# A change to a kernel

A Trainium2 kernel in Tile. Each change is traced through the code before it is run; then its result is given, and at the end why.

## The inputs

From the reference program:

~~~python
D_MODEL = 1024
BATCH = 1
SEQ = 256
DEPTH = 2
CHUNK = 64
Q_BLOCK = 128
N_GROUPS = 4
GROUP_WIDTH = D_MODEL // N_GROUPS
D_MIX = N_GROUPS * GROUP_WIDTH
HEAD_DIM = 64
N_HEADS_G = GROUP_WIDTH // HEAD_DIM
DIFF_D = HEAD_DIM // 2
Q_LORA = 256
KV_LORA = 128
QK_NOPE = 64
QK_ROPE = 32
V_HEAD = HEAD_DIM
ROPE_THETA = 10000.0
IDX_HEADS = 8
IDX_DIM = 32
TOPK_MAX = 256
BAND_CHUNKS = 8
REL_CLIP = 128
D_FF = 2816
N_EXPERTS = 8
TOP_K = 2
D_FF_EXPERT = 3584
N_DENSE = (DEPTH + 1) // 2
N_MOE = DEPTH // 2
EPS = 1e-6
IN_LAYOUT = (
    ('a_q', N_HEADS_G * 2 * DIFF_D), ('a_k', N_HEADS_G * 2 * DIFF_D), ('a_v', N_HEADS_G * 2 * DIFF_D),
    ('b_qd', Q_LORA), ('b_kvd', KV_LORA), ('b_kr', QK_ROPE),
    ('c_q', GROUP_WIDTH), ('c_k', GROUP_WIDTH), ('c_v', GROUP_WIDTH),
    ('c_qi', IDX_HEADS * IDX_DIM), ('c_ki', IDX_DIM), ('c_wi', IDX_HEADS),
    ('d_q', GROUP_WIDTH), ('d_k', GROUP_WIDTH), ('d_v', GROUP_WIDTH),
)
_drawn_inputs = setup_inputs
def setup_inputs(seed: int = 0) -> dict:
    key = jax.random.key(seed)
    ks = jax.random.split(key, 24)
    h = N_HEADS_G
    def nrm(k, shape, fan_in, s=1.0):
        return jax.random.normal(k, shape, jnp.float32) * (s * fan_in ** -0.5)
    def gain(k, shape):
        return 1.0 + 0.1 * jax.random.normal(k, shape, jnp.float32)
    return {
        'x': jax.random.normal(ks[0], (BATCH, SEQ, D_MODEL), jnp.float32),
        'c': jax.random.normal(ks[1], (BATCH, D_MODEL), jnp.float32),
        'ada_w': nrm(ks[2], (DEPTH, D_MODEL, 6 * D_MODEL), D_MODEL, 0.5),
        'ada_b': 0.02 * jax.random.normal(ks[3], (DEPTH, 6 * D_MODEL), jnp.float32),
        'mix_norm_g': gain(ks[4], (DEPTH, D_MODEL)),
        'ffn_norm_g': gain(ks[5], (DEPTH, D_MODEL)),
        'w_in': nrm(ks[6], (DEPTH, D_MODEL, D_IN), D_MODEL),
        'w_out': nrm(ks[7], (DEPTH, D_MIX, D_MODEL), D_MIX),
        'diff_lambda': 0.1 * jax.random.normal(ks[8], (DEPTH, 4, DIFF_D), jnp.float32),
        'diff_norm_g': gain(ks[9], (DEPTH, 2 * DIFF_D)),
        'mla_q_norm_g': gain(ks[10], (DEPTH, Q_LORA)),
        'mla_kv_norm_g': gain(ks[11], (DEPTH, KV_LORA)),
        'mla_w_uq': nrm(ks[12], (DEPTH, Q_LORA, h * (QK_NOPE + QK_ROPE)), Q_LORA),
        'mla_w_ukv': nrm(ks[13], (DEPTH, KV_LORA, h * (QK_NOPE + V_HEAD)), KV_LORA),
        'band_rel_bias': 0.2 * jax.random.normal(ks[14], (DEPTH, h, 2 * REL_CLIP + 1), jnp.float32),
        'ffn_w1': nrm(ks[15], (N_DENSE, D_MODEL, D_FF), D_MODEL),
        'ffn_w3': nrm(ks[16], (N_DENSE, D_MODEL, D_FF), D_MODEL),
        'ffn_w2': nrm(ks[17], (N_DENSE, D_FF, D_MODEL), D_FF),
        'moe_router': nrm(ks[18], (N_MOE, D_MODEL, N_EXPERTS), D_MODEL),
        'moe_w1': nrm(ks[19], (N_MOE, N_EXPERTS, D_MODEL, D_FF_EXPERT), D_MODEL),
        'moe_w3': nrm(ks[20], (N_MOE, N_EXPERTS, D_MODEL, D_FF_EXPERT), D_MODEL),
        'moe_w2': nrm(ks[21], (N_MOE, N_EXPERTS, D_FF_EXPERT, D_MODEL), D_FF_EXPERT),
        'final_norm_g': gain(ks[22], (D_MODEL,)),
    }
def setup_inputs(seed=0):
    import zlib
    import numpy as np
    out = dict(_drawn_inputs(seed))
    spreads = {}
    factors = {'diff_lambda': 3.77, 'mla_q_norm_g': 8.0, 'mla_kv_norm_g': 3.902, 'band_rel_bias': 3.832}
    for name, (base, spread) in spreads.items():
        noise = np.random.default_rng([zlib.crc32(name.encode()), seed]).standard_normal(out[name].shape)
        drawn = base * np.exp(spread * noise) if base else spread * noise
        out[name] = __import__('jax').numpy.asarray(drawn.astype(out[name].dtype))
    for name, factor in factors.items():
        out[name] = (out[name] * factor).astype(out[name].dtype)
    return out
~~~

## The kernel

This version passes the check below. Parts that the changes do not touch are left out, as marked.

~~~python
import math
from contextlib import ExitStack
import numpy as np
import concourse.bass as bass
import concourse.tile as tile
from concourse import mybir
from concourse._compat import with_exitstack
F32 = mybir.dt.float32
F32R = mybir.dt.float32r
BF = mybir.dt.bfloat16
I32 = mybir.dt.int32
U32 = mybir.dt.uint32
AF = mybir.ActivationFunctionType
ALU = mybir.AluOpType
AX = mybir.AxisListType
PSUM = bass.MemoryType.PSUM
P = 128
T = 256
D = 1024
KC = 8
# ... lines 21 to 23 left out
NE = 8
# ... lines 25 to 27 left out
S_C, S_MG, S_FG, S_AB, S_QG, S_KG, S_DG, N_S = 0, 8, 24, 40, 136, 140, 142, 144
C_TRI, C_IOTA, C_ALIBI, C_MASK, C_ROPE, N_C = 0, 128, 256, 1280, 1536, 1792
@with_exitstack
def trunk(ctx, tc, I, out):
    nc = tc.nc
    pe, act, dve, pool = nc.tensor, nc.scalar, nc.vector, nc.gpsimd
    const = ctx.enter_context(tc.tile_pool(name="const", bufs=1))
    ring = ctx.enter_context(tc.tile_pool(name="ring", bufs=NRAW))
    half = ctx.enter_context(tc.tile_pool(name="half", bufs=NHALF))
    main = ctx.enter_context(tc.tile_pool(name="main", bufs=1))
    ps = ctx.enter_context(tc.tile_pool(name="ps", bufs=1, space=PSUM))
    def bank(tag):
        return ps.tile([P, 512], F32, name=tag, tag=tag, bufs={"pj": 4, "sc": 2, "tp": 2}[tag])
    act.preload_act_table_set("natural_log_exp_and_others")
    def load(src, a, b):
        raw = ring.tile([P, 2048], F32, name="raw")
        v = raw[:, :a * b].rearrange("p (a b) -> p a b", a=a)
        nc.sync.dma_start(v, src)
        return v
    class Split:
        def __init__(self, v, a, b):
            self.per = max(1, 1024 // b)
            self.parts = []
            for k in range(0, a, self.per):
                n = min(self.per, a - k)
                hi = half.tile([P, 1024], F32R, name="hi")[:, :n * b].rearrange("p (a b) -> p a b", a=n)
                lo = half.tile([P, 1024], F32R, name="lo")[:, :n * b].rearrange("p (a b) -> p a b", a=n)
                act.copy(hi, v[:, k:k + n])
                dve.tensor_sub(lo, v[:, k:k + n], hi.bitcast(F32))
                self.parts.append((hi, lo))
        def __call__(self, k, c0, c1):
            hi, lo = self.parts[k // self.per]
            return hi[:, k % self.per, c0:c1], lo[:, k % self.per, c0:c1]
    def load_split(src, a, b):
        return Split(load(src, a, b), a, b)
    def rows(w, r0, nk, c0, c1):
        return w[r0:r0 + nk * P, c0:c1].rearrange("(k p) n -> p k n", p=P)
    class Acc:
        def __init__(self, tag):
            self.t = bank(tag)
            self.first = True
        def mm(self, o, lhsT, rhs, stop=False):
            pe.matmul(o, lhsT, rhs, start=self.first, stop=stop, skip_group_check=True)
            self.first = False
        def mm3(self, o, s, m, stop=False):
            self.mm(o, s[0], m[0])
            self.mm(o, s[0], m[1])
            self.mm(o, s[1], m[0], stop)
    def put_split(hi, lo, src):
        act.copy(hi, src)
        dve.tensor_sub(lo, src, hi.bitcast(F32))
    sm = const.tile([P, N_S], F32)
    nc.sync.dma_start(sm, I["small"])
    ident = const.tile([P, P], F32)
    nc.sync.dma_start(ident, I["ident"])
    x_raw = load(I["x"].rearrange("b (t p) d -> p (b t) d", p=P), 2, D)
    cz = const.tile([P, KC, 64], F32)
    dve.memset(cz, 0.0)
    sg = const.tile([P, KC], F32)
    act.activation(sg, sm[:, S_C:S_C + 8], AF.Exp, scale=-1.0)
    dve.tensor_scalar_add(sg, sg, 1.0)
    dve.reciprocal(sg, sg)
    dve.tensor_mul(cz[:, :, 32], sm[:, S_C:S_C + 8], sg)
    epst = const.tile([P, 1], F32)
# ... lines 92 to 97 stand in the diff
    class Ada:
        def __init__(self, l, m0, m1):
            self.l, self.m0, self.m1 = l, m0, m1
            self.todo = [(m, kh) for m in range(m0, m1) for kh in range(2)]
            self.acc = None
        def step(self):
            l, m0, m1 = self.l, self.m0, self.m1
            first = self.acc is None
            if first:
                self.acc = bank("pj")
            m, kh = self.todo.pop(0)
            w = load(rows(I["ada_w"][l], kh * 512, 4, m * 512, m * 512 + 512), 4, 512)
            for r in range(4):
                pe.matmul(self.acc[32 * r:32 * r + 32, :], cz[:, kh * 4 + r, 32 - (m - m0):64 - (m - m0)],
                          w[:, r, :], start=first, stop=not self.todo, skip_group_check=True,
                          tile_position=(0, 32 * r))
# ... lines 114 to 116 left out
            e = main.tile([P, 512], F32, name="rs")
# ... lines 118 to 133 left out
    def mod(l, i):
        return mods[l].rearrange("p m j -> p (m j)")[:, 8 * i:8 * i + 8]
    xT = const.tile([P, KC, T], F32)
    for t in range(2):
        for g in range(2):
            b = bank("tp").rearrange("p (k f) -> p k f", k=4)
            for k in range(4):
                pe.transpose(b[:, k], x_raw[:, t, (4 * g + k) * P:(4 * g + k + 1) * P], ident)
            dve.tensor_copy(xT[:, 4 * g:4 * g + 4, t * P:(t + 1) * P], b)
    def rsqrt_bcast(o, ms, n, f=1.0):
        u = main.tile([P, 2 * T], F32, name="rs")
        y, w = u[:, :n], u[:, T:T + n]
# ... lines 146 to 171 stand in the diff
            t = main.tile([P, T], F32, name="hn_t", bufs=2) if dst is None else dst[:, k]
            dve.tensor_mul(t, xT[:, k], rstd)
            yield t
    def modulate(l, gcol, ish, isc, ts, keep=None):
        A = main.tile([P, 8], F32, name="modA", bufs=2)
        dve.scalar_tensor_tensor(A, mod(l, isc), 1.0, sm[:, gcol:gcol + 8], op0=ALU.add, op1=ALU.mult)
        B = mod(l, ish)
        hi = main.tile([P, KC, T], F32R, name="hnh") if keep is None else None
# ... lines 180 to 193 stand in the diff
    xn = list(scaled(st.rstd(), xn))
    first = Ada(0, 0, 4)
    while first.todo:
        first.step()
    C = {}
    def constants_in():
        cst = load(I["cst"].rearrange("p (a n) -> p a n", a=1), 1, N_C)[:, 0]
        alibi = const.tile([P, 4, T], BF)
        dve.tensor_copy(alibi.rearrange("p h s -> p (h s)"), cst[:, C_ALIBI:C_ALIBI + 1024])
        mask = const.tile([P, T], F32)
        dve.tensor_copy(mask, cst[:, C_MASK:C_MASK + T])
        rope = const.tile([P, T], F32)
# ... lines 206 to 208 left out
        iota = const.tile([P, P], F32)
# ... lines 210 to 213 left out
    def mixer(l, wk, ts):
# ... lines 215 to 240 left out
        oTh = main.tile([P, KC, T], F32R, name="oTh")
        oTl = main.tile([P, KC, T], F32R, name="oTl")
        def attend(g, qk, ncomp, bias, v, rowed=False, extra=None, coef=None, post=None):
            for qt in range(2):
                n = P * (qt + 1)
                off = P if qt == 0 else 0
                sums = wk.tile([P, 8], F32, name="sums", bufs=2)
                probs = [None] * ncomp
# ... lines 249 to 252 left out
                for banks in turns:
                    accs = []
                    for js in banks:
                        acc = Acc("sc")
# ... lines 257 to 260 left out
                    for i in range(len(banks[0])):
                        for (acc, s), js in zip(accs, banks):
                            qk(acc, s[:, i], qt, js[i], n)
                    for (acc, s), js in zip(accs, banks):
# ... lines 265 to 267 left out
                        for i, j in enumerate(js):
                            dve.tensor_tensor_reduce(pr[:, i], s[:, i], bias(qt, j, off, n), scale=-1.0, scalar=-LOWEST,
                                                     op0=ALU.add, op1=ALU.min, accum_out=nm[:, i:i + 1])
                        for i, j in enumerate(js):
                            act.activation(pr[:, i], pr[:, i], AF.Exp, scale=-1.0, bias=nm[:, i:i + 1],
                                           accum_out=sums[:, j:j + 1])
                            probs[j] = pr[:, i]
# ... lines 275 to 289 stand in the diff
                    for h in range(4):
                        pe.transpose(b[:, h], probs[h][:, sb * P:sb * P + P], ident)
# ... lines 292 to 317 stand in the diff
                acc.mm(o, q[r:r + 64, h // 2, qt * P:qt * P + P], k[r:r + 64, h // 2, :n], True)
            return f
        def pair(c0, names, scale=1.0):
            aq, ak = Acc("pj"), Acc("pj")
            project(c0, c0 + 512, 4, [(aq, half2(aq)[:, 0], "fm", 0), (aq, half2(aq)[:, 1], "fm", 128),
                                      (ak, half2(ak)[:, 0], "fm", 256), (ak, half2(ak)[:, 1], "fm", 384)])
            k = wk.tile([P, 2, T], F32, name=names[1])
# ... lines 325 to 328 left out
            act.activation(q, half2(aq), AF.Copy, scale=scale)
# ... lines 330 to 338 left out
        def masked(qt, j, off, n):
# ... lines 340 to 358 left out
        dg = wk.tile([P, 1], F32, name="dg")
        dve.tensor_scalar_mul(dg, sm[:, S_DG + l:S_DG + l + 1], 1.0 - lam_init)
        sk = Acc("pj")
        raw = ring.tile([P, 2048], F32, name="raw")[:, :KC * 72].rearrange("p (k n) -> p k n", k=KC)
        nc.sync.dma_start(raw[:, :, :40], rows(w_in, 0, KC, 2208, 2248))
        nc.sync.dma_start(raw[:, :, 40:], rows(w_in, 0, KC, 1152, 1184))
        for k0 in range(0, KC, 4):
            w2_ = []
            for n in ("hi", "lo"):
                w2_.append(half.tile([P, 1024], F32R, name=n)[:, :512].rearrange("p (k n) -> p k n", k=4))
# ... lines 369 to 387 left out
        def indexer():
            for qt in range(2):
# ... lines 390 to 403 left out
                for i in range(8):
                    m8 = wk.tile([P, 8], F32, name="m8", bufs=2)
# ... lines 406 to 410 left out
        def group_c():
            cq, ck = pair(1184, ("cq", "ck"), 0.125)
            def slopes(acc, s, qt, js, off, n):
                acc.mm(s, ident_b, alibi[:, js.start:4:js.step, off:off + n])
            return lambda: attend(2, qk64(cq, ck), 4, lambda qt, j, off, n: sel[qt], cv, rowed=True, extra=slopes)
        def group_d():
            dq, dk = pair(2248, ("dq", "dk"), 0.125)
            adv = Acc("pj")
            project(2760, 3016, 8, [(adv, half2(adv)[:, 0], "tm0", 0), (adv, half2(adv)[:, 1], "tm1", 0)])
            vd = v_out("vd", adv)
            return lambda: attend(3, qk64(dq, dk), 4, lambda qt, j, off, n: rel[:, j, off:off + n], vd, rowed=True)
        def group_b():
            va, aqd = mixed(512, "va")
            qd = wk.tile([P, 2, T], F32, name="qd")
            act.copy(qd, half2(aqd))
            ab = Acc("pj")
            project(1024, 1152, 8, [(ab, half2(ab)[:, 0], "fm", 0)])
            kvd = wk.tile([P, 1, T], F32, name="kvd")
            act.copy(kvd, half2(ab)[:, 0:1])
            qnh = wk.tile([P, 2, T], F32R, name="qnh")
            qnl = wk.tile([P, 2, T], F32R, name="qnl")
            kvh = wk.tile([P, 1, T], F32R, name="kvh")
            kvl = wk.tile([P, 1, T], F32R, name="kvl")
# ... lines 434 to 440 stand in the diff
                for k in range(nk):
# ... lines 442 to 447 stand in the diff
            for k in range(2):
                w4 = wq_raw[:, k].rearrange("p (h n) -> p h n", h=4)
                for (o0, o1), (s0, s1) in (((0, 96), (0, 96)), ((96, 112), (80, 96)), ((112, 128), (64, 80))):
                    put_split(uqh[:, k, :, o0:o1], uql[:, k, :, o0:o1], w4[:, :, s0:s1])
            ukv = load_split(I["mla_w_ukv"][l].rearrange("(k p) n -> p k n", p=P), 1, 512)
            qb = wk.tile([96, 4, T], F32, name="qb")
            kb = wk.tile([96, 4, T], F32, name="kb")
            def turn(dst, src, nh):
                t1, t2 = (wk.tile([P, 512], F32, name="rl", bufs=2).rearrange("p (h n) -> p h n", h=2) for _ in range(2))
                dve.tensor_mul(t1[64:96, :nh], src[64:96], rope[64:96, None, :].to_broadcast([32, nh, T]))
                dve.tensor_mul(t2[64:96, :nh], src[96:128], rope[96:128, None, :].to_broadcast([32, nh, T]))
                dve.tensor_add(dst, t1[64:96, :nh], t2[64:96, :nh])
# ... lines 460 to 462 left out
            for h0 in range(0, 4, 2):
                a = Acc("pj")
                for h in range(2):
                    for k in range(2):
                        a.mm3(half2(a)[:, h], (uqh[:, k, h0 + h], uql[:, k, h0 + h]), (qnh[:, k], qnl[:, k]), k == 1)
                act.copy(qb[:64, h0:h0 + 2], half2(a)[:64])
                turn(qb[64:96, h0:h0 + 2], half2(a), 2)
            for h0 in range(0, 4, 2):
                a = Acc("pj")
                for h in range(2):
                    a.mm3(half2(a)[:, h], ukv(0, (h0 + h) * P, (h0 + h) * P + P), (kvh[:, 0], kvl[:, 0]), True)
                act.copy(kb[:64, h0:h0 + 2], half2(a)[:64])
            a = Acc("pj")
            uv = tuple(u.rearrange("p (h n) -> p h n", h=4)[:, :, 64:] for u in ukv(0, 0, 512))
            for t in range(2):
                a.mm3(half2(a)[:, t].rearrange("p (h n) -> p h n", h=4),
                      (kvh[:, 0, t * P:t * P + P], kvl[:, 0, t * P:t * P + P]), uv, True)
# ... lines 480 to 512 stand in the diff
        return scaled(st.rstd())
    def mix_out(l, oTh, oTl, tags):
        accs = [Acc(t) for t in tags]
        ys = [accs[k // 2].t[:, (k % 2) * T:(k % 2) * T + T] for k in range(KC)]
        order = [1, 0, 3, 2]
        for i, g in enumerate(order):
            w = load_split(rows(I["w_out"][l], g * 256, 2, 0, D), 2, D)
            for k in range(2):
                for d in range(KC):
                    accs[d // 2].mm3(ys[d], w(k, d * P, d * P + P), (oTh[:, 2 * g + k], oTl[:, 2 * g + k]),
                                     i == 3 and k == 1)
        return add_gated(ys, mod(l, 2))
    def dense(l, wk, ts):
# ... lines 526 to 529 left out
        w1, w3, w2 = I["ffn_w1"][0], I["ffn_w3"][0], I["ffn_w2"][0]
        gs = {}
        def hidden(s):
# ... lines 533 to 536 left out
            for f in range(2):
                acc = Acc("pj")
# ... lines 539 to 542 left out
                s1, gg = u[:, :T], u[:, T:]
# ... lines 544 to 550 left out
        def down(s):
            c = load_split(rows(w2, s * 256, 2, 0, D), 2, D)
            for f in range(2):
                for d in range(KC):
                    accs[d // 2].mm3(ys[d], c(f, d * P, d * P + P), gs[s][f], s == nst - 1 and f == 1)
# ... lines 556 to 562 left out
    with tc.tile_pool(name="wk", bufs=1) as wk:
# ... lines 564 to 567 left out
        ts = mix_out(0, *o, ["pj"] * 4)
        fill(2)
        ts = dense(0, wk, ts)
        fill(2)
        o = mixer(1, wk, ts)
        fill(16)
        ts = mix_out(1, *o, ["pj"] * 4)
    moe(tc, I, out, dict(locals()))
# ... lines 576 to 583 stand in the diff
        nc.sync.dma_start(rt, I["router"])
        acc = mk.tile([P, 2, D], F32, name="acc")
        for t in range(2):
            for g in range(2):
                b = bank("tp").rearrange("p (k f) -> p k f", k=4)
                for k in range(4):
                    pe.transpose(b[:, k], xT[:, 4 * g + k, t * P:(t + 1) * P], ident)
                act.copy(acc[:, t, g * 512:g * 512 + 512], b.rearrange("p k f -> p (k f)"))
        gfr = mk.tile([P, D], F32, name="gfr")
        for g in range(2):
            b = bank("tp").rearrange("p (k f) -> p k f", k=4)
            for k in range(4):
                pe.transpose(b[:, k], mod(1, 5)[:, 4 * g + k:4 * g + k + 1].to_broadcast([P, P]), ident)
            act.copy(gfr[:, g * 512:g * 512 + 512], b.rearrange("p k f -> p (k f)"))
        hn = mk.tile([P, KC, T], F32, name="xh")
        modulate(1, S_FG + 8, 3, 4, ts, keep=hn)
        lg = bank("tp")[:, :T]
        for kh in range(2):
            for r in range(4):
                pe.matmul(lg[32 * r:32 * r + 32], rt[:, kh * 4 + r], hn[:, kh * 4 + r], start=(kh == 0), stop=(kh == 1),
                          skip_group_check=True, tile_position=(0, 32 * r))
# ... lines 605 to 612 left out
        hth = main.tile([P, 2, D], F32R, name="hnh")
        htl = main.tile([P, 2, D], F32R, name="hnl")
        for t in range(2):
            for g in range(2):
                b = bank("pj").rearrange("p (k f) -> p k f", k=4)
                for k in range(4):
                    pe.transpose(b[:, k], hn[:, 4 * g + k, t * P:(t + 1) * P], ident)
                put_split(hth[:, t, g * 512:g * 512 + 512], htl[:, t, g * 512:g * 512 + 512],
                          b.rearrange("p k f -> p (k f)"))
        m8 = mk.tile([P, 2, 8], F32, name="m8")
        ix = mk.tile([P, 2, 8], U32, name="ix")
        ixf = mk.tile([P, 2, 8], F32, name="ixf")
        for t in range(2):
            dve.max(m8[:, t], lo_[:, t])
            dve.max_index(ix[:, t], m8[:, t], lo_[:, t])
        dve.tensor_copy(ixf, ix)
        oh = mk.tile([P, 2, 2, NE], F32, name="oh")
# ... lines 630 to 646 stand in the diff
        pp = Acc("tp")
        pv = pp.t[:, :24].rearrange("p (t e) -> p t e", t=3)
        pp.mm(pv[:, 0], tri_b, Sb[:, 0], True)
        pp.mm(pv[:, 1], ones_b, Sb[:, 0])
        pp.mm(pv[:, 1], tri_b, Sb[:, 1], True)
        pp.mm(pv[:, 2], ones_b, Sb[:, 0])
        pp.mm(pv[:, 2], ones_b, Sb[:, 1], True)
        pos = mk.tile([P, 3, NE], F32, name="pos")
        dve.tensor_copy(pos, pv)
        most = mk.tile([P, 1], F32, name="most")
        dve.tensor_reduce(most, pos[:, 2], AX.X, ALU.max)
        most_i = mk.tile([P, 1], I32, name="most_i")
        dve.tensor_copy(most_i, most)
        XG = {}
        def gather(pr):
            hot = mk.tile([P, 2, 2, P], F32R, name="hot", bufs=2)
            for e in range(2):
                for t in range(2):
                    dve.tensor_scalar(hot[:, t, e], iota, pos[:, t, 2 * pr + e:2 * pr + e + 1],
                                      S[:, t, 2 * pr + e:2 * pr + e + 1], op0=ALU.is_equal, op1=ALU.mult)
            where, names = (main, ("oTh", "oTl")) if pr % 2 == 0 else (mk, ("xh", "xl"))
            xh, xl = (where.tile([P, KC, T], F32R, name=n).rearrange("p k (e s) -> p k e s", e=2) for n in names)
            for k in range(KC):
                a = Acc("tp")
                v = a.t.rearrange("p (i e s) -> p i e s", i=2, e=2)
                for i, src in enumerate((hth, htl)):
                    for t in range(2):
# ... lines 674 to 680 stand in the diff
                    pe.transpose(b[:, t * P:t * P + P], hot[:, t, e].bitcast(F32), ident)
                dve.tensor_copy(st[:, e], b)
# ... lines 683 to 701 stand in the diff
                with tc.issue_after(last.ins):
                    act.preload_act_table_set("natural_log_exp_and_others")
            g = mk.tile([P, 512], F32, name="mg", bufs=2)
            dve.tensor_mul(g, h3, s1)
            return g
        def turn(g):
            b = bank("tp").rearrange("p (j s) -> p j s", j=4)
            for j in range(4):
                pe.transpose(b[:, j], g[:, j * P:j * P + P], ident)
            gh = mk.tile([P, 4, P], F32R, name="mgh", bufs=2)
            gl = mk.tile([P, 4, P], F32R, name="mgl", bufs=2)
            put_split(gh, gl, b)
            return gh, gl
        def down(e, c, gh, gl):
            if c == 0:
# ... lines 717 to 723 stand in the diff
                        oe[n].mm3(oe[n].t, (gh[:, jj], gl[:, jj]), ww(j, n * 512, n * 512 + 512),
# ... lines 725 to 744 stand in the diff
                gather(e // 2 + 1)
            if i + 1 < len(steps):
                h1 = up1(*steps[i + 1])
            gT = turn(g)
            if i + 1 < len(steps):
                g = up3(*steps[i + 1], h1)
# ... lines 751 to 811 stand in the diff
        for t in range(2):
            fo = ring.tile([P, 2048], F32, name="raw")
            sq, o = fo[:, :D], fo[:, D:]
            ss = mk.tile([P, 1], F32, name="fss", bufs=2)
            act.activation(sq, acc[:, t], AF.Square, accum_out=ss)
            v = mk.tile([P, 1], F32, name="fv", bufs=2)
            dve.tensor_scalar(v, ss, 1.0 / D, EPS, op0=ALU.mult, op1=ALU.add)
            y = mk.tile([P, 1], F32, name="fy", bufs=2)
            act.activation(y, v, AF.Ln)
            act.activation(y, y, AF.Exp, scale=-0.5)
            z = mk.tile([P, 1], F32, name="fz", bufs=2)
            dve.tensor_mul(z, v, y)
# ... lines 824 to 831 stand in the diff
    return (np.arange(P)[:, None] < 64) & (np.arange(T)[None, :] >= 192)
def constants():
    cst = np.zeros((P, N_C), np.float32)
    i = np.arange(P)
    cst[:, C_TRI:C_TRI + P] = i[:, None] < i[None, :]
    cst[:, C_IOTA:C_IOTA + P] = i[None, :]
# ... lines 838 to 857 left out
    offset = np.clip(np.arange(P)[:, None] + P - np.arange(T)[None, :], -128, 128) + 128
# ... lines 859 to 879 left out
~~~

## The check

Each version is built for the chip and then run in the instruction-level simulator with its race detector on. The run must end, and the outputs must be finite and agree with the reference within bounds. A version can fail by a data race, a semaphore race, a deadlock, NaN or inf, wrong values, a read of memory that it has not written, or a refusal by the build. The simulator fills memory that was never written with NaN and refuses most reads of bytes that still belong to an earlier tile. Tile gives a tile its slot at its first write; tiles of one tag take their slots in the order in which the code first writes them, while other ready work may be reordered; a deadlock over slots is found when the kernel is built. The race detector takes semaphore waits and drains, with what follows from them, as order. Queue order serves between TensorE's matmuls and transposes, except in the row-tile case below; on another engine it does not order a compute instruction's write after an earlier compute instruction's read, whatever the distance. It also counts as data races, when nothing orders them, two engines on one PSUM bank and 32-partition quadrant, reads included; two matmuls from different row tiles of one tiling mode into one bank and quadrant; and two Pool instructions in which different Q7 cores both read or both write the same 16 partitions, the cores being counted from each operand's start partition. A wait on an engine's compute instruction covers its earlier compute instructions. Most reads of SBUF or PSUM bytes last written under another tensor's name are refused, padding included.

## Change 1, to the kernel above

~~~diff
--- before.py
+++ after.py
@@ -92,6 +92,10 @@
     dve.memset(epst, EPS)
     ones_d = const.tile([P, P], F32)
     dve.memset(ones_d, 1.0 / D)
+    blocks = const.tile([P, P], F32)
+    dve.memset(blocks, 0.0)
+    for i in range(0, P, 64):
+        dve.memset(blocks[i:i + 64, i:i + 64], 1.0 / 64)
     ident_b = const.tile([P, P], BF)
     dve.tensor_copy(ident_b, ident)
     mods = {l: const.tile([P, 12, 4], F32, name=f"mods{l}") for l in range(2)}
@@ -146,26 +150,19 @@
         act.activation(w, ms, AF.Ln, bias=epst, scale=f)
         act.activation(y, w, AF.Exp, scale=-0.5)
         dve.scalar_tensor_tensor(w, ms, EPS / f, y, op0=ALU.add, op1=ALU.mult)
-        dve.tensor_mul(w, w, y)
-        dve.tensor_scalar(w, w, -0.5 * f, 1.5, op0=ALU.mult, op1=ALU.add)
-        dve.tensor_mul(o, w, y)
+        dve.scalar_tensor_tensor(w, w, -0.5 * f, y, op0=ALU.mult, op1=ALU.mult)
+        dve.scalar_tensor_tensor(o, w, 1.5, y, op0=ALU.add, op1=ALU.mult)
     class Stats:
-        def __init__(self):
-            self.sum = main.tile([P, T], F32, name="sqs")
-            self.n = 0
+        def __init__(self, nk):
+            self.nk, self.n, self.ms = nk, 0, bank("tp")[:, :T]
         def add(self, x):
-            if self.n == 0:
-                act.activation(self.sum, x, AF.Square)
-            else:
-                sq = main.tile([P, T], F32, name="sq", bufs=2)
-                act.activation(sq, x, AF.Square)
-                dve.tensor_add(self.sum, self.sum, sq)
+            sq = main.tile([P, T], F32, name="sq", bufs=2)
+            act.activation(sq, x, AF.Square)
+            pe.matmul(self.ms, ones_d, sq, start=(self.n == 0), stop=(self.n == self.nk - 1))
             self.n += 1
         def rstd(self):
-            ms = bank("tp")[:, :T]
-            pe.matmul(ms, ones_d, self.sum, start=True, stop=True)
             o = main.tile([P, T], F32, name="rstd")
-            rsqrt_bcast(o, ms, T, 8.0 / self.n)
+            rsqrt_bcast(o, self.ms, T, 8.0 / self.nk)
             return o
     def scaled(rstd, dst=None):
         for k in range(KC):
@@ -180,14 +177,14 @@
         lo = main.tile([P, KC, T], F32R, name="hnl") if keep is None else None
         for k, t in enumerate(ts):
             if keep is not None:
-                dve.tensor_scalar(keep[:, k], t, A[:, k:k + 1], B[:, k:k + 1], op0=ALU.mult, op1=ALU.add)
+                act.activation(keep[:, k], t, AF.Identity, scale=A[:, k:k + 1], bias=B[:, k:k + 1])
                 continue
             u = main.tile([P, T], F32, name="hn_u", bufs=2)
             act.activation(hi[:, k], t, AF.Identity, scale=A[:, k:k + 1], bias=B[:, k:k + 1])
-            dve.tensor_scalar(u, t, A[:, k:k + 1], B[:, k:k + 1], op0=ALU.mult, op1=ALU.add)
+            act.activation(u, t, AF.Identity, scale=A[:, k:k + 1], bias=B[:, k:k + 1])
             dve.tensor_sub(lo[:, k], u, hi[:, k].bitcast(F32))
         return hi, lo
-    st = Stats()
+    st = Stats(KC)
     for k in range(KC):
         st.add(xT[:, k])
     xn = main.tile([P, KC, T], F32, name="oTh")
@@ -275,15 +272,15 @@
                 rs = wk.tile([P, 8], F32, name="rsum", bufs=2)
                 dve.reciprocal(rs[:, :ncomp], sums[:, :ncomp])
                 if coef is not None:
-                    cf = wk.tile([P, 4], F32, name="cf", bufs=2)
-                    dve.scalar_tensor_tensor(cf, sums[:, 0:8:2], coef, rs[:, 1:8:2], op0=ALU.mult, op1=ALU.mult)
+                    dve.tensor_scalar_mul(rs[:, 1:8:2], rs[:, 1:8:2], coef)
                     for h in range(4):
-                        dve.scalar_tensor_tensor(probs[2 * h], probs[2 * h + 1], cf[:, h:h + 1], probs[2 * h],
-                                                 op0=ALU.mult, op1=ALU.add)
+                        dve.tensor_scalar_mul(probs[2 * h], probs[2 * h], rs[:, 2 * h:2 * h + 1])
+                        dve.scalar_tensor_tensor(probs[2 * h], probs[2 * h + 1], rs[:, 2 * h + 1:2 * h + 2],
+                                                 probs[2 * h], op0=ALU.mult, op1=ALU.add)
                     probs = probs[0::2]
-                    r4 = rs[:, 0:8:2]
                 else:
-                    r4 = rs[:, :4]
+                    for h in range(4):
+                        dve.tensor_scalar_mul(probs[h], probs[h], rs[:, h:h + 1])
                 pts = []
                 for sb in range(qt + 1):
                     b = bank("tp").rearrange("p (h n) -> p h n", h=4)
@@ -292,26 +289,17 @@
                     pt = wk.tile([P, 4, P], F32, name="pt", bufs=2)
                     act.copy(pt, b)
                     pts.append(pt)
-                ob = bank("tp")[:, :256].rearrange("p (h d) -> p h d", h=4)
-                for h in range(4):
+                ob = bank("tp")[:, :256].rearrange("p (c n) -> p c n", c=2)
+                for c in range(2):
                     for sb in range(qt + 1):
-                        pe.matmul(ob[:, h], pts[sb][:, h], v[:, sb, h * 64:h * 64 + 64], start=(sb == 0),
-                                  stop=(sb == qt))
-                o = wk.tile([P, 4, 64], F32, name="o", bufs=2)
-                dve.tensor_mul(o, ob, r4[:, :, None].to_broadcast([P, 4, 64]))
+                        for i in range(2):
+                            h = 2 * c + i
+                            pe.matmul(ob[64 * i:64 * i + 64, c], v[:, sb, h * 64:h * 64 + 64], pts[sb][:, h],
+                                      start=(sb == 0), stop=(sb == qt), skip_group_check=True,
+                                      tile_position=(0, 64 * i))
                 if post is not None:
-                    o = post(o)
-                b = bank("tp")[:, :256].rearrange("p (c n) -> p c n", c=2)
-                of = o.rearrange("p h d -> p (h d)")
-                for c in range(2):
-                    pe.transpose(b[:, c], of[:, c * P:c * P + P], ident)
-                dh, dl = (x[:, 2 * g:2 * g + 2, qt * P:qt * P + P] for x in (oTh, oTl))
-                if g == 0:
-                    u = wk.tile([P, 2, P], F32, name="ou")
-                    dve.tensor_scalar_mul(u, b, dg)
-                    put_split(dh, dl, u)
-                else:
-                    put_split(dh, dl, b)
+                    ob = post(ob)
+                put_split(*(x[:, 2 * g:2 * g + 2, qt * P:qt * P + P] for x in (oTh, oTl)), ob)
         def qk64(q, k):
             def f(acc, o, qt, h, n):
                 r = 64 * (h % 2)
@@ -434,7 +422,7 @@
             qg = wk.tile([P, 2], F32, name="qg")
             dve.tensor_scalar_mul(qg, sm[:, S_QG + 2 * l:S_QG + 2 * l + 2], 96.0 ** -0.5)
             for src, nk, gain, dh, dl in ((qd, 2, qg, qnh, qnl), (kvd, 1, sm[:, S_KG + l:S_KG + l + 1], kvh, kvl)):
-                st = Stats()
+                st = Stats(nk)
                 for k in range(nk):
                     st.add(src[:, k])
                 rstd = st.rstd()
@@ -442,6 +430,8 @@
                     u = main.tile([P, T], F32, name="hn_u", bufs=2)
                     dve.scalar_tensor_tensor(u, src[:, k], gain[:, k:k + 1], rstd, op0=ALU.mult, op1=ALU.mult)
                     put_split(dh[:, k], dl[:, k], u)
+            return va, lambda: group_b2(qnh, qnl, kvh, kvl)
+        def group_b2(qnh, qnl, kvh, kvl):
             wq_raw = load(I["mla_w_uq"][l].rearrange("(k p) n -> p k n", p=P), 2, 384)
             uqh = half.tile([P, 1024], F32R, name="hi").rearrange("p (k h n) -> p k h n", k=2, h=4)
             uql = half.tile([P, 1024], F32R, name="lo").rearrange("p (k h n) -> p k h n", k=2, h=4)
@@ -480,33 +470,37 @@
             vb = v_out("vb", a)
             def qk_b(acc, o, qt, h, n):
                 acc.mm(o, qb[:, h, qt * P:qt * P + P], kb[:, h, :n], True)
-            return va, lambda: attend(1, qk_b, 4, masked, vb)
+            return lambda: attend(1, qk_b, 4, masked, vb)
         def group_a(va):
             aq, aks = pair(0, (None, "aks"))
             spread(aq, 32.0 ** -0.5)
             def qk_a(acc, o, qt, j, n):
                 acc.mm(o, mq[:, j, qt * P:qt * P + P], aks[:, j // 4, :n], True)
-            def post_a(o):
-                sq = wk.tile([P, 4, 64], F32, name="o2")
-                act.activation(sq, o, AF.Square)
-                ms = wk.tile([P, 4], F32, name="ms4")
-                dve.tensor_reduce(ms, sq, AX.X, ALU.add)
-                r = wk.tile([P, 4], F32, name="rs4")
-                rsqrt_bcast(r, ms, 4, 1.0 / 64)
-                o2 = wk.tile([P, 4, 64], F32, name="o3")
-                dve.tensor_mul(o2, o, r[:, :, None].to_broadcast([P, 4, 64]))
-                return o2
+            def post_a(ob):
+                sq = wk.tile([P, 256], F32, name="o2")
+                act.activation(sq, ob.rearrange("p c n -> p (c n)"), AF.Square)
+                ms = bank("tp")[:, :256]
+                pe.matmul(ms, blocks, sq, start=True, stop=True)
+                r = wk.tile([P, 256], F32, name="o3")
+                rsqrt_bcast(r, ms, 256)
+                u = wk.tile([P, 2, P], F32, name="ou")
+                dve.scalar_tensor_tensor(u, ob, dg, r.rearrange("p (c n) -> p c n", c=2), op0=ALU.mult, op1=ALU.mult)
+                return u
             return lambda: attend(0, qk_a, 8, lambda qt, j, off, n: alibi[:, j // 2, off:off + n], va, coef=nlam,
                                   post=post_a)
         indexer()
-        va, attend_b = group_b()
+        va, up_b = group_b()
+        attend_a = group_a(va)
+        attend_b = up_b()
+        attend_a()
         attend_b()
-        group_a(va)()
-        group_d()()
-        group_c()()
+        attend_d = group_d()
+        attend_d()
+        attend_c = group_c()
+        attend_c()
         return oTh, oTl
     def add_gated(ys, gate):
-        st = Stats()
+        st = Stats(KC)
         for k in range(KC):
             dve.scalar_tensor_tensor(xT[:, k], ys[k], gate[:, k:k + 1], xT[:, k], op0=ALU.mult, op1=ALU.add)
             st.add(xT[:, k])
@@ -576,8 +570,8 @@
 def moe(tc, I, out, L):
     nc = tc.nc
     pe, act, dve = nc.tensor, nc.scalar, nc.vector
-    ring, main, bank, Acc, load, load_split, rows, put_split, modulate, mod, ts, xT, ident, epst, sm = (
-        L[n] for n in "ring main bank Acc load load_split rows put_split modulate mod ts xT ident epst sm".split())
+    ring, main, bank, Acc, load, Split, rows, put_split, modulate, mod, ts, xT, ident, epst, sm = (
+        L[n] for n in "ring main bank Acc load Split rows put_split modulate mod ts xT ident epst sm".split())
     iota, tri_b, ones_b = (L["C"][n] for n in ("iota", "tri_b", "ones_b"))
     with tc.tile_pool(name="mk", bufs=1) as mk:
         rt = mk.tile([P, KC, 32], F32, name="rt")
@@ -630,17 +624,7 @@
         for t in range(2):
             for i in range(2):
                 dve.tensor_scalar(oh[:, t, i], iota[:, :NE], ixf[:, t, i:i + 1], None, op0=ALU.is_equal)
-        gt = mk.tile([P, 2, 2], F32, name="gt")
-        dve.tensor_sub(gt[:, :, 1], m8[:, :, 1], m8[:, :, 0])
-        act.activation(gt[:, :, 1], gt[:, :, 1], AF.Exp)
-        dve.tensor_scalar_add(gt[:, :, 0], gt[:, :, 1], 1.0)
-        dve.reciprocal(gt[:, :, 0], gt[:, :, 0])
-        dve.tensor_mul(gt[:, :, 1], gt[:, :, 1], gt[:, :, 0])
-        G = mk.tile([P, 2, NE], F32, name="G")
         S = mk.tile([P, 2, NE], F32, name="S")
-        for t in range(2):
-            dve.tensor_scalar(G[:, t], oh[:, t, 0], gt[:, t, 0:1], None, op0=ALU.mult)
-            dve.scalar_tensor_tensor(G[:, t], oh[:, t, 1], gt[:, t, 1:2], G[:, t], op0=ALU.mult, op1=ALU.add)
         dve.tensor_add(S, oh[:, :, 0], oh[:, :, 1])
         Sb = mk.tile([P, 2, NE], BF, name="Sb")
         dve.tensor_copy(Sb, S)
@@ -674,7 +658,7 @@
                         a.mm(v[:, i], src[:, t, k * P:k * P + P], hot[:, t], t == 1)
                 act.copy(xh[:, k], v[:, 0])
                 dve.tensor_copy(xl[:, k], v[:, 1])
-            st = mk.tile([P, 2, T], F32R, name="st", bufs=2)
+            st = mk.tile([P, 2, T], F32, name="st", bufs=2)
             for e in range(2):
                 b = bank("tp")[:, :T]
                 for t in range(2):
@@ -683,19 +667,34 @@
             XG[pr] = xh, xl, st
         NC = D_FFE // 512
         GS, OE = {}, {}
-        def up(w, e, c):
+        queue, loaded = [], []
+        def wants(kind, e, c):
+            w = I["moe_" + kind][0, e]
+            for i in range(2):
+                if kind == "w2":
+                    queue.append((rows(w, c * 512 + i * 256, 2, 0, D), 2, D))
+                else:
+                    queue.append((rows(w, i * 512, 4, c * 512, c * 512 + 512), 4, 512))
+        def ahead(n):
+            while len(loaded) < n and queue:
+                src, a, b = queue.pop(0)
+                loaded.append((load(src, a, b), a, b))
+        def take():
+            ahead(1)
+            return Split(*loaded.pop(0))
+        def up(e, c):
             xh, xl, _ = XG[e // 2]
             a = Acc("pj")
             for kh in range(2):
-                ww = load_split(rows(w, kh * 512, 4, c * 512, c * 512 + 512), 4, 512)
+                ww = take()
                 for k in range(4):
                     kk = kh * 4 + k
                     a.mm3(a.t, (xh[:, kk, e % 2], xl[:, kk, e % 2]), ww(k, 0, 512), kk == KC - 1)
             return a.t
         def up1(e, c):
-            return up(I["moe_w1"][0, e], e, c)
+            return up(e, c)
         def up3(e, c, h1):
-            h3 = up(I["moe_w3"][0, e], e, c)
+            h3 = up(e, c)
             s1 = mk.tile([P, 512], F32, name="ms1", bufs=2)
             last = act.activation(s1, h1, AF.Silu)
             if (e, c) == steps[-1]:
@@ -717,7 +716,7 @@
                 OE[e] = [Acc("sc"), Acc("sc")]
             oe = OE[e]
             for jh in range(2):
-                ww = load_split(rows(I["moe_w2"][0, e], c * 512 + jh * 256, 2, 0, D), 2, D)
+                ww = take()
                 for j in range(2):
                     jj = jh * 2 + j
                     for n in range(2):
@@ -725,20 +724,90 @@
                                   c == NC - 1 and jj == 3)
         def back(e):
             st = XG[e // 2][2]
+            os = []
             for n in range(2):
-                o = mk.tile([P, 512], F32, name="eo")
+                o = mk.tile([P, 512], F32, name="eo", bufs=2)
                 dve.tensor_mul(o, OE[e][n].t, gfr[:, n * 512:n * 512 + 512])
-                oh_ = mk.tile([P, 512], F32R, name="eoh", bufs=2)
-                ol_ = mk.tile([P, 512], F32R, name="eol", bufs=2)
-                put_split(oh_, ol_, o)
+                os.append(o)
+            for t in range(2):
+                for n in range(2):
+                    b = bank("tp")
+                    pe.matmul(b, st[:, e % 2, t * P:t * P + P], os[n], start=True, stop=True)
+                    d = acc[:, t, n * 512:n * 512 + 512]
+                    dve.scalar_tensor_tensor(d, b, G[:, t, e:e + 1], d, op0=ALU.mult, op1=ALU.add)
+        def spare_load(src, a, b):
+            v = mk.tile([P, KC, T], F32, name="xh").rearrange("p k t -> p (k t)").rearrange("p (a b) -> p a b", a=a)
+            nc.sync.dma_start(v, src)
+            return v
+        def beyond(e):
+            hot = mk.tile([P, 2, P], F32R, name="bhot")
+            for t in range(2):
+                at = mk.tile([P, 1], F32, name="bat", bufs=2)
+                dve.tensor_scalar_add(at, pos[:, t, e:e + 1], -float(P))
+                dve.tensor_scalar(hot[:, t], iota, at, S[:, t, e:e + 1], op0=ALU.is_equal, op1=ALU.mult)
+            st = mk.tile([P, T], F32, name="bst")
+            b = bank("tp")[:, :T]
+            for t in range(2):
+                pe.transpose(b[:, t * P:t * P + P], hot[:, t].bitcast(F32), ident)
+            dve.tensor_copy(st, b)
+            x = mk.tile([P, KC, T], F32, name="xl")[:, :, :P]
+            for k in range(KC):
+                a = Acc("tp")
+                for i, src in enumerate((hth, htl)):
+                    for t in range(2):
+                        a.mm(a.t[:, :P], src[:, t, k * P:k * P + P], hot[:, t], i == 1 and t == 1)
+                dve.tensor_copy(x[:, k], a.t[:, :P])
+            oe = [Acc("sc"), Acc("sc")]
+            for c in range(NC):
+                hs = []
+                for w in (I["moe_w1"][0, e], I["moe_w3"][0, e]):
+                    a = Acc("pj")
+                    for kh in range(2):
+                        ww = spare_load(rows(w, kh * 512, 4, c * 512, c * 512 + 512), 4, 512)
+                        for k in range(4):
+                            a.mm(a.t, x[:, kh * 4 + k], ww[:, k], kh == 1 and k == 3)
+                    hs.append(a.t)
+                s1 = mk.tile([P, 512], F32, name="ms1", bufs=2)
+                act.activation(s1, hs[0], AF.Silu)
+                dve.tensor_mul(s1, hs[1], s1)
+                b = bank("tp").rearrange("p (j s) -> p j s", j=4)
+                for j in range(4):
+                    pe.transpose(b[:, j], s1[:, j * P:j * P + P], ident)
+                gT = mk.tile([P, 4, P], F32, name="mgh", bufs=2)
+                act.copy(gT, b)
+                for jh in range(2):
+                    ww = spare_load(rows(I["moe_w2"][0, e], c * 512 + jh * 256, 2, 0, D), 2, D)
+                    for j in range(2):
+                        for n in range(2):
+                            oe[n].mm(oe[n].t, gT[:, jh * 2 + j], ww[:, j, n * 512:n * 512 + 512],
+                                     c == NC - 1 and jh == 1 and j == 1)
+            for n in range(2):
+                o = mk.tile([P, 512], F32, name="eo", bufs=2)
+                dve.tensor_mul(o, oe[n].t, gfr[:, n * 512:n * 512 + 512])
                 for t in range(2):
                     a = Acc("tp")
-                    a.mm(a.t, st[:, e % 2, t * P:t * P + P], oh_)
-                    a.mm(a.t, st[:, e % 2, t * P:t * P + P], ol_, True)
+                    a.mm(a.t, st[:, t * P:t * P + P], o, True)
                     d = acc[:, t, n * 512:n * 512 + 512]
                     dve.scalar_tensor_tensor(d, a.t, G[:, t, e:e + 1], d, op0=ALU.mult, op1=ALU.add)
         steps = [(e, c) for e in range(NE) for c in range(NC)]
+        wants("w1", 0, 0)
+        wants("w3", 0, 0)
+        for i, (e, c) in enumerate(steps):
+            if i + 1 < len(steps):
+                wants("w1", *steps[i + 1])
+                wants("w3", *steps[i + 1])
+            wants("w2", e, c)
         gather(0)
+        gt = mk.tile([P, 2, 2], F32, name="gt")
+        dve.tensor_sub(gt[:, :, 1], m8[:, :, 1], m8[:, :, 0])
+        act.activation(gt[:, :, 1], gt[:, :, 1], AF.Exp)
+        dve.tensor_scalar_add(gt[:, :, 0], gt[:, :, 1], 1.0)
+        dve.reciprocal(gt[:, :, 0], gt[:, :, 0])
+        dve.tensor_mul(gt[:, :, 1], gt[:, :, 1], gt[:, :, 0])
+        G = mk.tile([P, 2, NE], F32, name="G")
+        for t in range(2):
+            dve.tensor_scalar(G[:, t], oh[:, t, 0], gt[:, t, 0:1], None, op0=ALU.mult)
+            dve.scalar_tensor_tensor(G[:, t], oh[:, t, 1], gt[:, t, 1:2], G[:, t], op0=ALU.mult, op1=ALU.add)
         g = up3(0, 0, up1(0, 0))
         for i, (e, c) in enumerate(steps):
             if e % 2 == 1 and c == 3 and e + 1 < NE:
@@ -751,61 +820,12 @@
             down(e, c, *gT)
             if c == NC - 1:
                 back(e)
-        def beyond(e):
-            hot = mk.tile([P, 2, 2, P], F32R, name="hot", bufs=2)[:, :, 0]
-            for t in range(2):
-                at = mk.tile([P, 1], F32, name="bat", bufs=2)
-                dve.tensor_scalar_add(at, pos[:, t, e:e + 1], -float(P))
-                dve.tensor_scalar(hot[:, t], iota, at, S[:, t, e:e + 1], op0=ALU.is_equal, op1=ALU.mult)
-            st = mk.tile([P, 2, T], F32, name="st", bufs=2)[:, 0]
-            b = bank("tp")[:, :T]
-            for t in range(2):
-                pe.transpose(b[:, t * P:t * P + P], hot[:, t].bitcast(F32), ident)
-            dve.tensor_copy(st, b)
-            x = main.tile([P, KC, T], F32, name="oTh")[:, :, :P]
-            for k in range(KC):
-                a = Acc("tp")
-                for i, src in enumerate((hth, htl)):
-                    for t in range(2):
-                        a.mm(a.t[:, :P], src[:, t, k * P:k * P + P], hot[:, t], i == 1 and t == 1)
-                dve.tensor_copy(x[:, k], a.t[:, :P])
-            oe = [Acc("sc"), Acc("sc")]
-            for c in range(NC):
-                hs = []
-                for w in (I["moe_w1"][0, e], I["moe_w3"][0, e]):
-                    a = Acc("pj")
-                    for kh in range(2):
-                        ww = load(rows(w, kh * 512, 4, c * 512, c * 512 + 512), 4, 512)
-                        for k in range(4):
-                            a.mm(a.t, x[:, kh * 4 + k], ww[:, k], kh == 1 and k == 3)
-                    hs.append(a.t)
-                s1 = mk.tile([P, 512], F32, name="ms1", bufs=2)
-                act.activation(s1, hs[0], AF.Silu)
-                g = mk.tile([P, 512], F32, name="mg", bufs=2)
-                dve.tensor_mul(g, hs[1], s1)
-                b = bank("tp").rearrange("p (j s) -> p j s", j=4)
-                for j in range(4):
-                    pe.transpose(b[:, j], g[:, j * P:j * P + P], ident)
-                gT = mk.tile([P, 4, P], F32, name="mgh", bufs=2)
-                act.copy(gT, b)
-                for jh in range(2):
-                    ww = load(rows(I["moe_w2"][0, e], c * 512 + jh * 256, 2, 0, D), 2, D)
-                    for j in range(2):
-                        for n in range(2):
-                            oe[n].mm(oe[n].t, gT[:, jh * 2 + j], ww[:, j, n * 512:n * 512 + 512],
-                                     c == NC - 1 and jh == 1 and j == 1)
-            for n in range(2):
-                o = mk.tile([P, 512], F32, name="eo")
-                dve.tensor_mul(o, oe[n].t, gfr[:, n * 512:n * 512 + 512])
-                for t in range(2):
-                    a = Acc("tp")
-                    a.mm(a.t, st[:, t * P:t * P + P], o, True)
-                    d = acc[:, t, n * 512:n * 512 + 512]
-                    dve.scalar_tensor_tensor(d, a.t, G[:, t, e:e + 1], d, op0=ALU.mult, op1=ALU.add)
-        many = nc.values_load(most_i[0:1, 0:1], min_val=0, max_val=T)
-        with tc.If(many > P):
-            for e in range(NE):
-                beyond(e)
+            if (e, c) == (3, NC - 1):
+                ahead(5)
+                many = nc.values_load(most_i[0:1, 0:1], min_val=0, max_val=T)
+                with tc.If(many > P):
+                    for x in range(NE):
+                        beyond(x)
         fg = ring.tile([P, 2048], F32, name="raw")[:, :D]
         fgi = I["final_norm_g"]
         nc.sync.dma_start(fg, bass.AP(tensor=fgi.tensor, offset=fgi.offset, ap=[[0, P], [1, D]]))
@@ -824,8 +844,10 @@
             dve.tensor_mul(z, z, y)
             dve.tensor_scalar(z, z, -0.5, 1.5, op0=ALU.mult, op1=ALU.add)
             dve.tensor_mul(z, z, y)
-            dve.scalar_tensor_tensor(o, acc[:, t], z, fg, op0=ALU.mult, op1=ALU.mult)
-            nc.sync.dma_start(out[0, t * P:t * P + P], o)
+            for n in range(0, D, 512):
+                dve.scalar_tensor_tensor(o[:, n:n + 512], acc[:, t, n:n + 512], z, fg[:, n:n + 512], op0=ALU.mult,
+                                         op1=ALU.mult)
+                nc.sync.dma_start(out[0, t * P:t * P + P, n:n + 512], o[:, n:n + 512])
 NRAW = 5
 NHALF = 4
 def hidden():
~~~

### Trace

1. The hunks in order.
- `blocks`: new const [128,128], block diagonal 1/64, VectorE memsets.
- `rsqrt_bcast`: three VectorE ops fused into two. `Stats(nk)` holds a "tp" bank and accumulates by matmul.
- `modulate`: `tensor_scalar` becomes ScalarE Identity.
- `attend`: probabilities are normalised before the transposes. `ob` is produced transposed with column tiles 0 and 64; the final transpose goes.
- `group_b` is split, `post_a` is rewritten on PSUM, and the groups are reordered.
- `moe`: gates move after `gather(0)`, `st` becomes F32, and weights come from a queue (`wants`, `ahead`, `take`) on tag "raw".
- `back` uses fp32 matmuls, "eo" bufs=2.
- `beyond` uses tags "bhot", "bat", "bst", "xl", "xh", "ms1", "mgh", "eo", "pj", "sc", "tp". Its `tc.If` moves inside the loop, after expert 3.
- The final store is split in two halves of 512.

2. `rsqrt_bcast`. Old: w=(ms+EPS/f)·y·y, then (−0.5f·w+1.5)·y. New: w=(ms+EPS/f)·y, w=(w·−0.5f)·y, o=(w+1.5)·y. These are the same expression. Each op has at most one PSUM input, `ms`.

3. `Stats`. `ones_d` is 1/1024, so ms = Σx²/1024 over nk·128 features, and f=8/nk gives the mean. The group starts at `self.n == 0`. Does a held "tp" bank starve the two slots? Between `Stats(...)` and `rstd()` the printed code takes no other "tp" bank. `ys` sit on "pj" in `mix_out`; the tags in `dense` are left out. `Stats` itself holds one slot, and `rsqrt_bcast` frees it.

4. Normalisation. Old: (p0 + coef·s0/s1·p1)/s0 = p0/s0 + coef·p1/s1. New: `rs[:, 1:8:2]` times coef, p0·rs0, then p1·rs1 + that. Equal.

5. The `ob` matmuls. lhsT `v[:, sb, h*64:h*64+64]` is [128,64], rhs `pts[sb][:, h]` is [128,128], the output is 64 partitions at 64·i, matching `tile_position=(0, 64 * i)`. Do the groups clear each other's bits? The Trainium skill, "PSUM — Partial Sum Buffer", says a starting matmul clears bits over the bank only on the quadrants it writes. For qt=1: c=0 starts i=0 (quadrants 0–1) and i=1 (quadrants 2–3), then both accumulate at sb=1. c=1 starts only after c=0 is complete, and clears bits, not data. Feature index 128c+64i+d equals 64h+d, the old layout. All share row tile 0.

6. `post_a`. `ms` from `blocks` is the mean over each head's 64 partitions, so f=1 replaces 1/64. `rsqrt_bcast` with n=256 fills `u` [128,512] exactly. "tp" holds `ob` and `ms`, two of two; `ms` takes the slot of the last `b`, freed by `act.copy(pt, b)`. `dg` stays per-partition, as in the old transposed `u`. The new op has one PSUM tensor, `ob`.

7. Group reorder. `group_a(va)` now precedes `up_b()`. Its "pj" accumulators are read into `aks` and by `spread`, whose body is left out. `group_b2` takes one "hi" and one "lo" for `uqh`/`uql` and one each for `ukv`, within NHALF=4.

8. The weight queue. Order pushed: w1(0), w3(0), then per step i: w1(i+1), w3(i+1), w2(i). Order taken: `up1(0,0)`, `up3(0,0)`, then `up1` next, `up3` next, `down`. They match. `ahead(5)` after `back(3)` loads w1(4,1)×2, w3(4,1)×2 and w2(4,0) first half: five "raw" tiles of NRAW=5, read after the If. `beyond` avoids "raw" through `spare_load`, so that tag holds no cycle.

9. `back`. `st` and `os[n]` are both F32. `os` holds two "eo" of bufs=2, both read before the function ends. `G` is written before its first read in `back(0)`.

10. The If position, tag by tag. Tile schedules the If block as one unit, so a tile written inside needs a slot whose earlier holder is finished before the block. State at step (3,6), i=27:
- `gather(1)` ran at (1,3), pr odd: `xh`, `xl` from `mk` tags "xh", "xl", bufs=1. They serve experts 2 and 3. The last reads are `up1(3,6)` and `up3(3,6)`, issued at step (3,5). They are free before the If.
- `gather(2)` ran at (3,3), pr even: `main` "oTh"/"oTl". `beyond` now avoids "oTh" with "xl". Its "hot" and "st" tiles are avoided with "bhot", "bst".
- `h1 = up1(4,0)` and h3 in `up3(4,0,h1)` are both read inside `up3` before the If, so "pj" is free.
- `g` for (4,0) on "mg" is live across the If, read by `turn(g)` afterwards. `beyond` dropped "mg" and multiplies into `s1`.
- "ms1" of (4,0) is read by `tensor_mul(g, h3, s1)` before the If.
- "mgh" of (3,6) is read by `down(3,6)`. OE[3] on "sc" is read by `back(3)`; OE[4] is created at `down(4,0)`, after the If.
- "eo" and "tp" tiles are all consumed in `back(3)`.
No tag used inside the block has a holder read after it.

11. Cycles inside `beyond`. `spare_load` uses one "xh" slot: each load waits for the four matmuls on the previous one, which need only `x` ("xl"), `gT` and a bank. "pj" takes two of four. "xl" passes from expert to expert after the last `a.mm(a.t, x[...])`. [128,8,256] flattens to 2048 = 4·512 = 2·1024. `gather(3)` at (5,3) retakes "xh"/"xl" after the block and writes all eight k before `up` reads them. `hn` on "xh" was read out earlier by the router and the transposes.

12. Is the branch taken? 256 tokens × 2 over 8 experts averages 64; `most` above 128 is unlikely. If taken, `beyond(x)` adds into `acc` for all experts at this point. Addition order changes only rounding, and `pos`, `S`, `G`, `gfr`, `hth` are already written. Silu inside the block runs with the Silu set already active from `up3(4,0)`, and Silu follows it.

13. Can the five preloads block the unit? They need the "raw" slots of w3(4,0) and w2(3,6), released by `Split` copies before the If. Their readers need "hi"/"lo" slots after it; the block takes none.

14. Space. Removed: "sqs" 1 KiB, "eoh" and "eol" 8 KiB, "o" 2 KiB. Added: `blocks` 512 B, second "eo" 2 KiB, "bhot" 1 KiB, "bst" 1 KiB. The net falls.

15. Final store. `o[:, n:n+512]` is written by VectorE and then read by its own DMA; the two DRAM ranges are disjoint.

16. Weighing. The arithmetic rewrites in steps 2 to 6 are identities, and the PSUM groups in `ob` that are open together stay in separate quadrants. The riskiest new access is the `tc.If` placed mid-pipeline with five "raw" tiles and `g` live across it. It is closed by `spare_load` on "xh", `x` on "xl", the tag "bst" and `dve.tensor_mul(s1, hs[1], s1)`, which keep "raw", "oTh", "st" and "mg" out of the block. The remaining risk is a slot deadlock at build. The forecast is a pass.

Verdict before the run: it passes the check (chance of passing: 66 in 100).

### Result

The version passed the check.

## Why change 1 passed

A near version deadlocked:

~~~text
DeadlockException: Deadlock detected!
Tile hi_14334 (needed by I-14336, InstTensorCopy from kernel.py::55) is waiting for a slot of tag 'hi' (without tag= or offset=, a tile's tag is its name) of pool 'half' (bufs=4); all of that tag's slots are held by hi_14284, hi_14288, hi_14304, hi_14308.
Tile st_10914 (needed by I-10906, BassTileConditionalBlock from kernel.py::827) is waiting for a slot of tag 'st' (without tag= or offset=, a tile's tag is its name) of pool 'mk' (bufs=2); only 1 of that tag's slots is held (by st_10269), but this control-flow block can't start until as many are free as its body uses.
[cut]
~~~

From that version to this one:

~~~diff
--- before.py
+++ after.py
@@ -741,10 +741,10 @@
             return v
         def beyond(e):
-            hot = mk.tile([P, 2, 2, P], F32R, name="hot", bufs=2)[:, :, 0]
+            hot = mk.tile([P, 2, P], F32R, name="bhot")
             for t in range(2):
                 at = mk.tile([P, 1], F32, name="bat", bufs=2)
                 dve.tensor_scalar_add(at, pos[:, t, e:e + 1], -float(P))
                 dve.tensor_scalar(hot[:, t], iota, at, S[:, t, e:e + 1], op0=ALU.is_equal, op1=ALU.mult)
-            st = mk.tile([P, 2, T], F32, name="st", bufs=2)[:, 0]
+            st = mk.tile([P, T], F32, name="bst")
             b = bank("tp")[:, :T]
             for t in range(2):
@@ -770,9 +770,8 @@
                 s1 = mk.tile([P, 512], F32, name="ms1", bufs=2)
                 act.activation(s1, hs[0], AF.Silu)
-                g = mk.tile([P, 512], F32, name="mg", bufs=2)
-                dve.tensor_mul(g, hs[1], s1)
+                dve.tensor_mul(s1, hs[1], s1)
                 b = bank("tp").rearrange("p (j s) -> p j s", j=4)
                 for j in range(4):
-                    pe.transpose(b[:, j], g[:, j * P:j * P + P], ident)
+                    pe.transpose(b[:, j], s1[:, j * P:j * P + P], ident)
                 gT = mk.tile([P, 4, P], F32, name="mgh", bufs=2)
                 act.copy(gT, b)
~~~

The risk lay in moving `with tc.If(many > P)` into the expert loop, under `if (e, c) == (3, NC - 1)`, while tiles for expert 4 are live. The deciding rule comes from the near version's message: the block cannot start until as many slots of a tag are free as its body uses.

There `beyond` took `st` from tag "st" (bufs=2). `gather(2)`, issued at e=3, c=3, had written an "st" tile, likely `st_10269`, whose readers `back(4)` and `back(5)` come after the block. One slot was held, and eight `beyond` calls want both. The waiting `hi_14334` is likely downstream of that stall.

This version uses `name="bst"` and `name="bhot"`, tags with no holder outside the block. `dve.tensor_mul(s1, hs[1], s1)` keeps "mg" out, where `g` for (4,0) is live until `turn(g)` after the block; the printed message is cut and does not name "mg", so its own deadlock is likely, not run.

The kernel before the change used "st", "hot" and "mg" in `beyond` too, but its If stood after the whole loop, once every `gather`, `back(e)` and `turn(g)` had read them. The remaining shared tags ("xh", "xl", "ms1", "mgh", "eo", "pj", "sc", "tp") have their last readers before the block.

On a chip. No chip run of this version is shown, and a pass in the simulator leaves that open.

The trace in hindsight. Step 10 decided it: it went tag by tag at step (3,6) and named "bst" and the dropped "mg", which the near run confirms for "st". Step 13 names the holders of only four of the five "raw" slots: the fifth is the second half of w1(4,0), which `up1` also copied out before the If.

Steps 3 and 7 rested on left-out lines (the tags in `dense`, the body of `spread`). Step 12's "unlikely" is a guess, and the pass does not show whether the branch ran, so the values from `beyond` may be not run. The result settles step 16's doubt: the build finds no slot deadlock.

To carry over. When a `tc.If` block is moved into the middle of a pipelined loop, list every pool tag its body allocates and check that no tile of that tag is written before the block and read after it, unless as many of the tag's slots stay free as the body uses. One free slot of two is not enough when the body uses both.
